# A change to a kernel

A Trainium2 kernel in Tile. Each change is traced through the code before it is run; then its result is given, and at the end why.

## The inputs

From the reference program:

~~~python
D_MODEL = 1024
BATCH = 1
SEQ = 1024
DEPTH = 1
HEAD_DIM = 64
FOX_HEADS = 8
FOX_WIDTH = FOX_HEADS * HEAD_DIM
DIFF_HEADS = 4
DIFF_QK_DIM = 64
DIFF_V_DIM = 2 * DIFF_QK_DIM
DIFF_WIDTH = DIFF_HEADS * DIFF_V_DIM
MIX_WIDTH = FOX_WIDTH + DIFF_WIDTH
D_FF = ((8 * D_MODEL + 767) // 768) * 256
BLOCK_Q = 128
EPS = 1e-6
NEG_INF = -1e30
SPLIT_SIZES = (
    FOX_WIDTH,
    FOX_WIDTH,
    FOX_WIDTH,
    FOX_HEADS,
    2 * DIFF_HEADS * DIFF_QK_DIM,
    2 * DIFF_HEADS * DIFF_QK_DIM,
    DIFF_WIDTH,
)
IN_WIDTH = sum(SPLIT_SIZES)
MIX_WIDTH_2 = D_MODEL
POOL_WIDTH = MIX_WIDTH_2 // 2
POOL_WINDOWS = (2, 4, 8, 16)
N_POOL_GROUPS = len(POOL_WINDOWS)
POOL_GROUP = POOL_WIDTH // N_POOL_GROUPS
NA_WIDTH = MIX_WIDTH_2 - POOL_WIDTH
NA_HEAD_DIM = 64
NA_HEADS = NA_WIDTH // NA_HEAD_DIM
GRID_W = 64
WIN_ROWS = 8
WIN_COLS = 16
COL_BLOCK = 16
COL_BAND = 2 * WIN_COLS
N_COL_BLOCKS = GRID_W // COL_BLOCK
D_FF_2 = 4 * D_MODEL
IN_WIDTH_2 = POOL_WIDTH + 3 * NA_WIDTH
def setup_inputs(seed=0):
    out = dict(first_inputs(seed))
    for name, value in second_inputs(seed + 1).items():
        if name != "x":
            out[name + "_2"] = value
    return out
def setup_inputs(seed=0):
    import zlib
    import numpy as np
    out = dict(_drawn_inputs(seed))
    spreads = {}
    factors = {'lambda_k1': 3.017,
     'lambda_q2': 3.182,
     'diff_norm_g': 4.685,
     'ffn_norm_g': 4.048,
     'norm_mix_g_2': 4.786,
     'norm_mlp_g_2': 3.349,
     'final_g_2': 2.875}
    for name, (base, spread) in spreads.items():
        noise = np.random.default_rng([zlib.crc32(name.encode()), seed]).standard_normal(out[name].shape)
        drawn = base * np.exp(spread * noise) if base else spread * noise
        out[name] = __import__('jax').numpy.asarray(drawn.astype(out[name].dtype))
    for name, factor in factors.items():
        out[name] = (out[name] * factor).astype(out[name].dtype)
    return out
~~~

## The kernel

This version passes the check below. Parts that the changes do not touch are left out, as marked.

~~~python
from contextlib import ExitStack
import numpy as np
import concourse.bass as bass
import concourse.tile as tile
from concourse import mybir
from concourse.masks import make_identity
from concourse._compat import with_exitstack
F32 = mybir.dt.float32
F32R = mybir.dt.float32r
AF = mybir.ActivationFunctionType
ALU = mybir.AluOpType
PSUM = bass.MemoryType.PSUM
DRAM = bass.MemoryType.DRAM
P = 128
NT = 8
NK = 8
S = 1024
EPS = 1e-6
NEG = -1e30
LAM_INIT = 0.2
BIG = 3.0e38
def f32(ap):
    return ap.bitcast(F32)
class Weights:
    def __init__(self, k, raw_pool, depth):
        self.k, self.raw_pool, self.depth = k, raw_pool, depth
        self.todo, self.loaded = [], []
        self.pool_low = False
    def add(self, aps):
        self.todo += aps
    def prefetch(self, depth=None):
        while self.todo and len(self.loaded) < (depth or self.depth):
            ap = self.todo.pop(0)
            n = ap.shape[-1]
            raw = self.raw_pool.tile([P, 2112], F32, tag="raw", name="raw")
            self.k.nc.sync.dma_start(raw[:, :n], ap)
            self.loaded.append((raw, n))
    def ring(self, *pools):
        self.slots = [p for p, n in pools for _ in range(n)]
    def get(self):
        self.prefetch(1)
        raw, n = self.loaded.pop(0)
        out, m = [], n // 2
        for k in range(2):
            pool = self.slots.pop(0)
            self.slots.append(pool)
            h = pool.tile([P, max(m, 1024)], F32R, tag="wh", name="wh")
            l = pool.tile([P, max(m, 1024)], F32R, tag="wl", name="wl")
            self.k.split(h[:, :m], l[:, :m], raw[:, k * m:(k + 1) * m], self.pool_low)
            out.append((h[:, :m], l[:, :m]))
        self.prefetch()
        return out
class Kern:
    def __init__(self, tc, ctx, a):
        self.tc, self.nc, self.a = tc, tc.nc, a
        nc = self.nc
        self.const = ctx.enter_context(tc.tile_pool(name="const", bufs=1))
        self.raw = ctx.enter_context(tc.tile_pool(name="rawp", bufs=2))
        self.sm = ctx.enter_context(tc.tile_pool(name="small", bufs=8))
        self.ps = ctx.enter_context(tc.tile_pool(name="ps", bufs=4, space=PSUM))
        self.dram = ctx.enter_context(tc.tile_pool(name="scr", bufs=1, space=DRAM))
        self.ident = self.const.tile([P, P], F32, name="ident")
        make_identity(nc, self.ident)
        self.mhalf = self.const.tile([P, 1], F32, name="mhalf")
        nc.vector.memset(self.mhalf, -0.5)
        self.w = Weights(self, self.raw, 2)
    def one(self):
        return self.ps.tile([P, 512], F32, tag="one", name="one", bufs=8)
    def stat(self, n=1):
        return self.sm.tile([P, n], F32, tag=f"st{n}", name="st")
    def split(self, h, l, src, pool=False):
        self.nc.scalar.activation(h, src, AF.Copy)
        (self.nc.gpsimd if pool else self.nc.vector).tensor_tensor(l, src, f32(h), ALU.subtract)
    def rstd(self, ss, width):
        v = self.stat()
        self.nc.vector.tensor_scalar(v, ss, 1.0 / width, EPS, ALU.mult, ALU.add)
        r = self.stat()
        self.nc.gpsimd.tensor_tensor(r, v, self.mhalf, ALU.pow)
        return r
    def rms(self, y, x, g, out=None, width=1024):
        ss = self.stat()
        self.nc.scalar.activation(y, x, AF.Square, accum_out=ss)
        r = self.rstd(ss, width)
        self.nc.vector.scalar_tensor_tensor(y if out is None else out, x, r, g, ALU.mult, ALU.mult)
    def gain(self, pool, i, name):
        g = pool.tile([P, 1024], F32, tag=name, name=name, bufs=1)
        self.nc.sync.dma_start(g, self.a["gains"][i:i + 1, :].partition_broadcast(P))
        return g
    def to_act(self, y, t):
        nc = self.nc
        actH, actL = self.act
        for b in range(2):
            ps = self.one()
            for j in range(4):
                k = 4 * b + j
                nc.tensor.transpose(ps[:, j * P:(j + 1) * P], y[:, k * P:(k + 1) * P], self.ident)
            v = ps.rearrange("p (k t) -> p k t", t=P)
            self.split(actH[:, 4 * b:4 * b + 4, t * P:(t + 1) * P],
                       actL[:, 4 * b:4 * b + 4, t * P:(t + 1) * P], v)
    def act_tiles(self, pool):
        aH = pool.tile([P, NK, S], F32R, name="actH")
        aL = pool.tile([P, NK, S], F32R, name="actL")
        self.act = (aH, aL)
        return aH, aL
    def proj_T(self, ps, w, cols, half, part=None):
        aH, aL = self.act
        n = 0
        for j in range(2):
            wH, wL = (y.rearrange("p (k c) -> p k c", k=4) for y in w[j])
            for w_, ac in ((wH, aH), (wH, aL), (wL, aH)):
                for k in range(4):
                    if part is None or n // 8 == part:
                        self.nc.tensor.matmul(ps, lhsT=w_[:, k, cols:cols + P],
                                              rhs=ac[:, 4 * j + k, half * 512:half * 512 + 512],
                                              start=(n == 0), stop=(n == 23))
                    n += 1
    def proj_tok(self, ps, w, t):
        aH, aL = self.act
        n = 0
        for j in range(2):
            wH, wL = (y.rearrange("p (k c) -> p k c", k=4) for y in w[j])
            for w_, ac in ((wH, aH), (wL, aH), (wH, aL)):
                for k in range(4):
                    self.nc.tensor.matmul(ps, lhsT=ac[:, 4 * j + k, t * P:(t + 1) * P], rhs=w_[:, k, :],
                                          start=(n == 0), stop=(n == 23))
                    n += 1
    def down(self, x, ops, t):
        nc = self.nc
        dst = [self.one(), self.one()]
        n, last = 0, 12 * len(ops) - 2
        for aH, aL, w in ops:
            for kk in range(2):
                wH, wL = w[kk]
                for a_, w_ in ((aH, wH), (aH, wL), (aL, wH)):
                    for h in range(2):
                        nc.tensor.matmul(dst[h], lhsT=a_[:, kk, t * P:(t + 1) * P],
                                         rhs=w_[:, h * 512:(h + 1) * 512],
                                         start=(n < 2), stop=(n >= last))
                        n += 1
        for h, p_ in enumerate(dst):
            xs = x[:, t, h * 512:(h + 1) * 512]
            nc.vector.tensor_tensor(xs, p_, xs, ALU.add)
    @staticmethod
    def weave(main, fill, reserve=0.0, lead=0.0):
        pt, ft = sum(m[1] for m in main) - lead, sum(c for _, c in fill) - reserve
        fill, pd, fd, nf = list(fill), -lead, 0.0, 0
        def one():
            nonlocal fd, nf
            g, c = fill.pop(0)
            g()
            fd += c
            nf += 1
        for f, c, *need in main:
            while need and nf < need[0]:
                one()
            f()
            pd += c
            while fill and fd / ft < pd / pt and fd < ft:
                one()
        while fill:
            one()
    def qk(self, qh, ql, khl, nk):
        out = []
        for c in range(0, nk, 512):
            w = min(512, nk - c)
            ps = self.one()[:, :w]
            self.nc.tensor.matmul(ps, lhsT=qh, rhs=khl[:, c:c + w], start=True, stop=False)
            self.nc.tensor.matmul(ps, lhsT=ql, rhs=khl[:, c:c + w], start=False, stop=True)
            out.append(ps)
        return out
    def softmax_exp(self, banks, bias, e):
# ... lines 172 to 184 left out
    def load_qk(self, pool, qd, kd, hd, bufs):
        nc = self.nc
        qh = pool.tile([P, S], F32R, tag="qh", name="qh", bufs=bufs)
        ql = pool.tile([P, S], F32R, tag="ql", name="ql", bufs=bufs)
        khl = pool.tile([P, S], F32R, tag="khl", name="khl", bufs=bufs)
        e = slice(hd * 64, (hd + 1) * 64)
        for j in range(2):
            h = slice(j * 64, (j + 1) * 64)
            nc.sync.dma_start(f32(khl)[h], kd[j, e])
            nc.sync.dma_start(f32(qh)[h], qd[0, e])
            nc.sync.dma_start(f32(ql)[h], qd[1, e])
        return qh, ql, khl
    def load_v(self, pool, vd, c0, n):
        nc = self.nc
        out = []
        kts = 1024 // n
        for j in range(NT // kts):
            v = pool.tile([P, 1024], F32R, tag="v", name="v", bufs=4)
            v = v.rearrange("p (t c) -> p t c", c=n)
            nc.sync.dma_start(f32(v), vd[:, j * kts:(j + 1) * kts, c0:c0 + n])
            out += [v[:, k, :] for k in range(kts)]
        return out
    def transposes(self, pool, pair, g):
        nc = self.nc
        out = []
        for m in range(g + 1):
            ps = self.one()
            n = 0
            for kt in (2 * m, 2 * m + 1):
                for q in range(2):
                    if kt > 2 * g + q:
                        continue
                    nc.tensor.transpose(ps[:, n * P:(n + 1) * P], pair[q][:, kt * P:(kt + 1) * P], self.ident)
                    n += 1
            ph = pool.tile([P, 512], F32R, tag="pth", name="pth", bufs=4)
            pl = pool.tile([P, 512], F32R, tag="ptl", name="ptl", bufs=4)
            self.split(ph[:, :n * P], pl[:, :n * P], ps[:, :n * P])
            out.append((ph, pl))
        return out
    def head_out(self, pool, dst, ps, odd, n, view=None):
        nc = self.nc
        lo, hi = (64, 0) if odd else (0, 64)
        tmp = pool.tile([P, n], F32, tag="htmp", name="htmp", bufs=1)
        nc.scalar.activation(tmp[lo:lo + 64, :], ps[hi:hi + 64, :n], AF.Copy)
        a, b = ps[lo:lo + 64, :n], tmp[lo:lo + 64, :]
        if view:
            a, b = view(a), view(b)
        nc.vector.tensor_tensor(dst, a, b, ALU.add)
    def evac_qk(self, pool, ps, scale):
        nc = self.nc
        h = pool.tile([P, 512], F32R, tag="sh", name="sh")
        l = pool.tile([P, 512], F32R, tag="sl", name="sl")
        nc.scalar.activation(h, ps, AF.Copy, scale=scale)
        nc.vector.scalar_tensor_tensor(l, ps, scale, f32(h), ALU.mult, ALU.subtract)
        return h, l
    def norm_load(self, pool, gi):
        nc = self.nc
        xt, ys = [None] * NT, [None] * NT
        def load(t):
            xt[t] = pool.tile([P, S], F32, tag="e", name="xt", bufs=6)
            nc.sync.dma_start(xt[t], self.a["x"][t * P:(t + 1) * P, :])
        load(0)
        g = pool.tile([P, S], F32, tag="bias", name="gmix")
        nc.sync.dma_start(g, self.a["gains"][gi:gi + 1, :].partition_broadcast(P))
        load(1)
        self.w.prefetch(1)
        def norm(t):
            if t + 2 < NT:
                load(t + 2)
            ys[t] = pool.tile([P, S], F32, tag="b", name="y")
            self.rms(ys[t], xt[t], g)
        return norm, lambda t: self.to_act(ys[t], t)
    def block1_mix(self, enter_x):
        nc, tc, a = self.nc, self.tc, self.a
        mxd = [self.dram.tile([P, S], F32, name=f"mx{i}") for i in range(8)]
        vd = [self.dram.tile([P, NT, 512], F32, name=f"vd{i}") for i in range(4)]
        qd = [self.dram.tile([2, P, S], F32, name=f"q{i}") for i in range(8)]
        kd = [self.dram.tile([2, P, S], F32, name=f"k{i}") for i in range(8)]
        cd = self.dram.tile([8, S], F32, name="cd")
        pieces = [a["wv0"], a["wv"][0], a["wqk"][0], a["wqk"][1]]
        pieces += [{"v": lambda i: a["wv"][i - 1], "f": lambda i: a["wqk"][i], "d": lambda i: a["wqk"][4 + i]}[k](i)
                   for k, i in self.FILL]
        self.w.add(pieces)
        at_ctx = tc.tile_pool(name="att", bufs=2)
        at = at_ctx.__enter__()
        cT = at.tile([P, NT, 8], F32, name="cT", bufs=1)
        lam = at.tile([P, 1], F32, name="lam", bufs=1)
        tri = at.tile([P, P], F32, name="tri", bufs=1)
        gd = at.tile([P, P], F32, name="gd", bufs=1)
        at2_ctx = tc.tile_pool(name="att2", bufs=2)
        with tc.tile_pool(name="act", bufs=1, side="right") as apool, \
                tc.tile_pool(name="w1", bufs=2, side="right") as wp, \
                tc.tile_pool(name="stage", bufs=2, side="right") as st:
            self.act_tiles(apool)
            with tc.tile_pool(name="w1b", bufs=2, side="right") as wpb:
                self.w.ring((wp, 2), (wpb, 2))
                norm, trans = self.norm_load(at, 0)
                w = self.w.get()
                for t in range(NT):
                    norm(t)
                lf = at.tile([P, NT, 8], F32, name="lf", bufs=1)
                for t in range(NT + 2):
                    if t < NT:
                        trans(t)
                    if t == 4:
                        w1 = self.w.get()
                    if t >= 2:
                        self.proj_v(st, w, vd, 0, t - 2, lf)
                nc.sync.dma_start(tri, a["tri"])
                nc.sync.dma_start(gd, a["gd"][0:1, :].partition_broadcast(P))
                nc.vector.tensor_scalar(gd, gd, 1.0 - LAM_INIT, None, ALU.mult)
                self.lambda_(at, lam)
                for t in range(NT):
                    self.proj_v(st, w1, vd, 1, t, lf)
                    if t == 1:
                        finish = self.forget(at, lf, cT, cd)
                    if t == 3:
                        w = self.w.get()
                for n in range(2):
                    for f, _ in self.proj_qk(st, qd, kd, n, w):
                        f()
                    w = None
                    if n == 0:
                        w = self.w.get()
                        finish()
            at2 = at2_ctx.__enter__()
            self.w.ring((wp, 2))
            fill, done = [], {("f", 0): 0, ("f", 1): 0}
            for kind, i in self.FILL:
                if kind == "v":
                    fill += self.proj_v_all(st, vd, i)
                else:
                    fill += self.proj_qk(st, qd, kd, i if kind == "f" else 4 + i)
                done[kind, i] = len(fill)
            fox = lambda i: self.fox_pair(at, at2, i, qd[i], kd[i], vd, cd, cT, tri, mxd[i], done["f", i])
            diff = lambda h: self.diff_head(at, at2, h, qd[4 + h], kd[4 + h], vd, gd, lam, mxd[4 + h], done["d", h])
            units = fox(0) + fox(1) + diff(0) + fox(2) + diff(1) + fox(3) + diff(2) + diff(3)
            steps = self.pipeline(units)
            cut = next(n for n, m in enumerate(steps) if m[2:] and m[2] == len(fill))
            self.weave(steps[:cut], fill)
        x = enter_x()
        steps = [m[:2] for m in steps[cut:]]
        self.weave(steps, self.w_out_early(x, mxd, (0, 1, 2), self.ops), 20.0, 6.0)
        at2_ctx.__exit__(None, None, None)
        at_ctx.__exit__(None, None, None)
        return x, mxd
    FILL = (("v", 2), ("d", 0), ("f", 2), ("d", 1), ("f", 3), ("v", 3), ("d", 2), ("d", 3))
    def proj_v(self, st, w, vd, pc, t, lf=None):
        nc = self.nc
        width = 264 if pc == 0 else 256
        ps = self.one()
        self.proj_tok(ps[:, :width], w, t)
        vt = st.tile([P, 512], F32R, tag="sh", name="vt")
        if pc < 2:
            v4 = vt.rearrange("p (u s e) -> p u s e", u=2, s=4)
            s4 = ps[:, :256].rearrange("p (u s e) -> p u s e", u=2, s=2)
            self.split(v4[:, :, 0:4:3, :], v4[:, :, 1:3, :], s4)
        else:
            v4 = vt.rearrange("p (u s e) -> p u s e", u=2, s=2)
            s4 = ps[:, :256].rearrange("p (u e) -> p u e", u=2)
            self.split(v4[:, :, 0, :], v4[:, :, 1, :], s4)
        nc.sync.dma_start(vd[pc][:, t, :], f32(vt))
        if pc == 0:
            nc.vector.tensor_copy(lf[:, t, :], ps[:, 256:264])
    def proj_v_all(self, st, vd, pc):
        w = []
        def f(t):
            if t == 0:
                w.append(self.w.get())
            self.proj_v(st, w[0], vd, pc, t)
        return [(lambda t=t: f(t), 2.6) for t in range(NT)]
    def proj_qk(self, st, qd, kd, i, w=None):
        nc = self.nc
        state = {"w": w}
        def f(qi, half, part):
            if state["w"] is None:
                state["w"] = self.w.get()
            if part == 0:
                state["ps"] = self.one()
            ps = state["ps"]
            self.proj_T(ps, state["w"], qi * P, half, part)
            if part == 2:
                hl = self.evac_qk(st, ps, 0.125 if qi == 0 else 1.0)
                for x in range(2):
                    nc.sync.dma_start((qd, kd)[qi][i][x, :, half * 512:(half + 1) * 512], f32(hl[x]))
        return [(lambda q=q, h=h, p=p: f(q, h, p), 1.73) for q in range(2) for h in range(2) for p in range(3)]
    def lambda_(self, vp, lam):
        nc, a = self.nc, self.a
        lv_ = vp.tile([P, 256], F32, tag="htmp", name="lv", bufs=1)
        lv = lv_.rearrange("p (a b) -> p a b", a=4)
        nc.sync.dma_start(lv_, a["lams"][0:1, :].partition_broadcast(P))
        prod = vp.tile([P, 64], F32, tag="dt1", name="lprod", bufs=1)
        e = []
        for j in range(2):
# ... lines 379 to 382 left out
            nc.scalar.activation(ex, acc, AF.Exp)
            e.append(ex)
        nc.vector.tensor_tensor(lam, e[0], e[1], ALU.subtract)
        nc.vector.tensor_scalar(lam, lam, LAM_INIT, None, ALU.add)
    def forget(self, at, lfT, cT, cd):
        nc, a = self.nc, self.a
        mk = lambda nm: at.tile([8, S], F32, tag="e", name=nm, bufs=6)
        lf = mk("lf")
        for t in range(0, NT, 4):
            pf = self.one()
            for k in range(4):
                nc.tensor.transpose(pf[:8, k * P:(k + 1) * P], lfT[:, t + k, :], self.ident)
            nc.vector.tensor_copy(lf[:, t * P:(t + 4) * P], pf[:8, :])
        b = at.tile([8, 1], F32, tag="bf", name="bf", bufs=1)
        nc.sync.dma_start(b, a["b_forget"])
        z, u, t1, t2, t3 = mk("z"), mk("u"), mk("t1"), mk("t2"), mk("t3")
        nc.vector.tensor_scalar(z, lf, b, None, ALU.add)
        nc.scalar.activation(u, z, AF.Abs)
        nc.scalar.activation(u, u, AF.Exp, scale=-1.0)
# ... lines 402 to 414 left out
        def finish():
            ps = self.one()
            for t in range(NT):
                nc.tensor.transpose(ps[:, t * 8:t * 8 + 8], u[:, t * P:(t + 1) * P], self.ident[:8, :8])
            nc.vector.tensor_copy(cT.rearrange("p t h -> p (t h)"), ps[:, :64])
        return finish
    GROUPS = (3, 0, 2, 1)
    @staticmethod
    def pipeline(units):
        out = []
        n = len(units)
        get = lambda k, j: units[k][j] if 0 <= k < n and len(units[k]) > j else []
        for k in range(-2, n + 4):
            out += get(k + 2, 4)
            s1, s2, s3, s4 = get(k, 0), get(k - 2, 1), get(k - 3, 2), get(k - 4, 3)
            m = max(1, len(s1) // max(1, len(s3)))
            for j in range(max(len(s1), m * len(s3))):
                out += s1[j:j + 1]
                if j % m == 0:
                    out += s3[j // m:j // m + 1]
            out += s2 + s4
        return out
    def fox_pair(self, at, at2, i, qd, kd, vd, cd, cT, tri, mxd, need):
        nc = self.nc
        units = []
        st = {}
        def load(hd):
            h = 2 * i + hd
            nc_row = at.tile([P, S], F32, tag="bias", name="negc")
            nc.sync.dma_start(nc_row, cd[h:h + 1, :].partition_broadcast(P))
            st[hd] = self.load_qk(at2, qd, kd, hd, 3) + (self.load_v(at2, vd[i // 2], (h % 4) * P, P), nc_row)
        def scores(u, hd, g, q):
            if u["first"] and hd == 0 and q == 0:
                st["mix"] = at2.tile([P, S], F32, tag="mix", name="mix", bufs=1)
# ... lines 449 to 453 left out
            b = at.tile([P, S], F32, tag="b", name="b")
# ... lines 455 to 457 left out
            e = at.tile([P, S], F32, tag="e", name="e", bufs=6)
            r = self.softmax_exp(ps, b[:, :nk], e[:, :nk])
            nc.gpsimd.tensor_scalar(e[:, :nk], e[:, :nk], r, 1.0, ALU.mult, ALU.mult)
            u["e"].append(e)
        def values(u, hd, g):
            v = st[hd][3]
            o = self.one()
            for kt in range(2 * g + 2):
                full = kt < 2 * g + 1
                off = (kt % 2) * 256
                for x in range(2):
                    p_ = u["pts"][kt // 2][x]
                    last = kt == 2 * g + 1 and x == 1
                    nc.tensor.matmul(o[:, :256] if full else o[:, 128:256], lhsT=v[kt],
                                     rhs=p_[:, off:off + (256 if full else 128)],
                                     start=(kt == 0 and x == 0), stop=last)
            self.head_out(at, st["mix"][hd * 64:(hd + 1) * 64, g * 256:(g + 1) * 256], o, hd == 1, 256)
            if hd == 1 and g == self.GROUPS[-1]:
                nc.sync.dma_start(mxd, st["mix"])
        for hd in range(2):
            for g in self.GROUPS:
                u = {"e": [], "first": g == self.GROUPS[0]}
                def trans(u=u, g=g):
                    u["pts"] = self.transposes(at2, u["e"], g)
                qc = lambda q: 0.12 * (2 * g + q + 1)
                units.append(([(lambda u=u, hd=hd, g=g, q=q: scores(u, hd, g, q), qc(q)) for q in range(2)],
                              [(trans, 0.11 * (4 * g + 3))],
                              [(lambda u=u, hd=hd, g=g: values(u, hd, g), 0.22 * (2 * g + 2))],
                              [], [(lambda hd=hd: load(hd), 0.0, need)] if u["first"] else []))
        return units
    def diff_head(self, at, at2, h, qd, kd, vd, gd, lam, mxd, need):
        nc = self.nc
        units = []
        st = {}
        def load():
            st["al"] = at.tile([P, S], F32, tag="bias", name="alibi")
            nc.sync.dma_start(st["al"], self.a["alibi"][:, h, :])
            st["qk"] = [self.load_qk(at2, qd, kd, c, 3) for c in range(2)]
            st["v"] = self.load_v(at2, vd[2 + h // 2], (h % 2) * 256, 256)
        def scores(u, g, q, c):
            if u["first"] and q == 0 and c == 0:
                st["mix"] = at2.tile([P, S], F32, tag="mix", name="mix", bufs=1)
# ... lines 500 to 504 left out
            if c == 0:
                e = at.tile([P, S], F32, tag="e", name="e", bufs=6)
            else:
                e = at.tile([P, S], F32, tag="b", name="e1")
            r = self.softmax_exp(ps, st["al"][:, S - nk:], e[:, :nk])
            if c == 0:
                u["e"].append(e)
                u["r"] = r
            else:
# ... lines 514 to 517 left out
        def values(u, g, q):
            qt = 2 * g + q
            o = self.one()
            for kt in range(qt + 1):
# ... lines 522 to 524 left out
                for x in range(2):
                    nc.tensor.matmul(o[:, :256], lhsT=u["pts"][kt // 2][x][:, n * P:(n + 1) * P], rhs=st["v"][kt],
                                     start=(kt == 0 and x == 0), stop=(kt == qt and x == 1))
            t1 = at.tile([P, P], F32, tag="dt1", name="dt1", bufs=1)
            t2 = at.tile([P, P], F32, tag="dt2", name="dt2", bufs=4)
# ... lines 530 to 534 left out
            nc.vector.scalar_tensor_tensor(t2, t1, r, gd, ALU.mult, ALU.mult)
            u["o"].append(t2)
        def turn(u, g):
            tp = self.one()
            for q in range(2):
                nc.tensor.transpose(tp[:, q * P:(q + 1) * P], u["o"][q], self.ident)
            nc.scalar.activation(st["mix"][:, 2 * g * P:(2 * g + 2) * P], tp[:, :256], AF.Copy)
            if g == self.GROUPS[-1]:
                nc.sync.dma_start(mxd, st["mix"])
        for g in self.GROUPS:
            u = {"e": [], "o": [], "first": g == self.GROUPS[0]}
            def trans(u=u, g=g):
                u["pts"] = self.transposes(at2, u["e"], g)
            units.append(([(lambda u=u, g=g, q=q, c=c: scores(u, g, q, c), 0.12 * (2 * g + q + 1))
                           for q in range(2) for c in range(2)],
                          [(trans, 0.11 * (4 * g + 3))],
                          [(lambda u=u, g=g, q=q: values(u, g, q), 0.22 * (2 * g + q + 1)) for q in range(2)],
                          [(lambda u=u, g=g: turn(u, g), 0.22)],
                          [(load, 0.0, need)] if u["first"] else []))
        return units
    def mix_load(self, mxd, c, pool=False):
        m = self.raw.tile([P, 2112], F32, tag="raw", name="mixin")
        m = m[:, :2048].rearrange("p (k t) -> p k t", k=2)
        for kk in range(2):
            self.nc.sync.dma_start(m[:, kk, :], mxd[2 * c + kk])
        mh, ml = self.ahal()
        self.split(mh, ml, m, pool)
        return mh, ml
    def mix_ops(self, mxd, c):
        return self.mix_load(mxd, c) + (self.w.get(),)
    def w_out(self, x, mxd, cs):
        ops = {}
        def f(c, t):
            if t == 0:
                ops[c] = self.mix_ops(mxd, c)
            self.down(x, [ops[c]], t)
        return [(lambda c=c, t=t: f(c, t), 2.6) for c in cs for t in range(NT)]
    def w_out_early(self, x, mxd, cs, ops):
        def f(c, t):
            if c == cs[0] and t == 0:
                for k in cs[:2]:
                    ops[k] = self.mix_load(mxd, k, True)
            if t == 0:
                ops[c] += (self.w.get(),)
            if t == 4 and c + 1 not in ops:
                ops[c + 1] = self.mix_load(mxd, c + 1, True)
            self.down(x, [ops[c]], t)
        return [(lambda c=c, t=t: f(c, t), 2.6) for c in cs for t in range(NT)]
    def ahal(self):
        return (self.ap.tile([P, 2, S], F32R, tag="ah", name="ah"),
                self.ap.tile([P, 2, S], F32R, tag="al", name="al"))
    def down_norm(self, pool, x, ops, gains, names, lag=3, final=None):
        gs = [self.gain(pool, i, n) for i, n in zip(gains, names)]
        ys = []
        def trans(t):
            if final is None:
                self.to_act(ys[t], t)
        for t in range(NT):
            self.down(x, ops, t)
            if len(gs) > 1:
                y = pool.tile([P, S], F32, tag="y", name="y")
                self.rms(y, x[:, t, :], gs[0], out=x[:, t, :])
            y = pool.tile([P, S], F32, tag="y", name="y")
            self.rms(y, x[:, t, :], gs[-1])
            ys.append(y)
            if final is not None:
                self.nc.sync.dma_start(final[t * P:(t + 1) * P, :], y)
            if t >= lag:
                trans(t - lag)
        return [lambda t=t: trans(t) for t in range(NT - lag, NT)]
    def ffn(self, x, n_f, gated, tail):
        nc, tc = self.nc, self.tc
        with tc.tile_pool(name="tf", bufs=2) as tp:
            pend = None
            nch = n_f // 2
            for c in range(nch):
                ah, al = self.ahal()
                ws = [self.w.get()]
                if gated:
                    ws.append(self.w.get())
                order = [(kk, half) for kk in range(2) for half in range(2)]
                if c == 0:
                    order = [(0, 0), (1, 0), (0, 1), (1, 1)]
                for n, (kk, half) in enumerate(order):
                    sl = slice(half * 512, half * 512 + 512)
                    f = tp.tile([P, 512], F32, tag="f", name="f")
                    m = tp.tile([P, 512], F32, tag="m", name="m")
# ... lines 622 to 632 left out
                    self.split(ah[:, kk, sl], al[:, kk, sl], m)
                    if c == 0 and n < 2:
                        for g in tail[n * 2:n * 2 + 2]:
                            g()
                if c == nch - 1:
                    return [pend + (self.w.get(),), (ah, al, self.w.get())]
                if pend:
                    op = pend + (self.w.get(),)
                    for t in range(NT):
                        self.down(x, [op], t)
                pend = (ah, al)
    def block2_mix(self, x, mxd, tail, st, w_out_start):
        nc, tc, a = self.nc, self.tc, self.a
        vnd = self.dram.tile([4, 64, 4, 1024], F32, name="vn")
        qd = [self.dram.tile([2, P, S], F32, name=f"nq{i}") for i in range(4)]
        kd = [self.dram.tile([2, P, S], F32, name=f"nk{i}") for i in range(4)]
        with tc.tile_pool(name="na", bufs=2, side="right") as at:
            for pc in range(2):
                w = self.w.get()
                for t in range(NT):
                    if pc == 0 and t >= NT - len(tail):
                        tail[t - (NT - len(tail))]()
                    ps = self.one()
                    self.proj_tok(ps[:, :256], w, t)
                    vt = st.tile([P, 512], F32R, tag="sh", name="vt")
                    v4 = vt.rearrange("p (u s e) -> p u s e", u=2, s=4)
                    s4 = ps[:, :256].rearrange("p (u s e) -> p u s e", u=2, s=2)
                    self.split(v4[:, :, 0:4:3, :], v4[:, :, 1:3, :], s4)
                    for r in range(2):
                        nc.sync.dma_start(vnd[t // 2, :, (t % 2) * 2 + r, pc * 512:(pc + 1) * 512],
                                          f32(vt)[r * 64:(r + 1) * 64])
            for i in range(2):
                for f, _ in self.na_proj(at, st, qd, kd, i):
                    f()
            units, fill = [], []
            for i in range(4):
                units += self.na_pair(at, i, qd[i], kd[i], vnd, mxd[4 + i])
            for i in (2, 3):
                fill += self.na_proj(at, st, qd, kd, i)
            more, last = self.pool_mix(at, st, mxd)
            fill += more
            first = []
            def w_out(t):
                if t == 0:
                    first.append(w_out_start())
                self.down(x, first, t)
            fill += [(lambda t=t: w_out(t), 2.6) for t in range(NT)]
            fill.insert(len(fill) - 3, last)
            self.weave(self.pipeline(units), fill, 3.0)
    def na_proj(self, at, st, qd, kd, i):
        nc = self.nc
        state = {"w": None}
        def f(qi, half, part):
            if state["w"] is None:
                state["w"] = self.w.get()
            if part == 0:
                state["ps"] = self.one()
            ps = state["ps"]
            self.proj_T(ps, state["w"], qi * P, half, part)
            if part < 2:
                return
            h = st.tile([P, 512], F32R, tag="sh", name="sh")
            l = st.tile([P, 512], F32R, tag="sl", name="sl")
            f = at.tile([P, 512], F32, tag="ws", name="sf", bufs=1)
            if qi == 0:
                fv = f.rearrange("p (j r c) -> p r j c", j=4, r=8)
                pv = ps.rearrange("p (r j c) -> p r j c", r=8, j=4)
                nc.scalar.activation(fv, pv, AF.Copy, scale=0.125)
            else:
                fv = f.rearrange("p (g c r) -> p g r c", g=2, r=4)
                pv = ps.rearrange("p (g r c) -> p g r c", g=2, r=4)
                nc.scalar.activation(fv, pv, AF.Copy)
            self.split(h, l, f)
            for x, sx in ((0, h), (1, l)):
                d, src = (qd, kd)[qi][i][x], f32(sx)
                if qi == 0:
                    d = d.rearrange("e (j f c) -> e j f c", j=4, f=2)[:, :, half, :]
                    src = src.rearrange("e (j c) -> e j c", j=4)
                else:
                    d = d[:, half * 512:(half + 1) * 512]
                nc.sync.dma_start(d, src)
        return [(lambda q=q, h=h, p=p: f(q, h, p), 1.73) for q in range(2) for h in range(2) for p in range(3)]
    def na_pair(self, at, i, qd, kd, vnd, mxd):
        nc = self.nc
        units = []
        st = {}
        def load(hd):
            if hd == 0:
                st["mix"] = at.tile([P, S], F32, tag="mix", name="mix", bufs=2)
            st[hd] = self.load_qk(at, qd, kd, hd, 2)
        def scores(u, hd, j):
            if j == 0:
                load(hd)
            h = 2 * i + hd
            qh, ql, khl = st[hd]
            kv = khl.rearrange("p (g c r) -> p g c r", g=4, c=64)
            b0 = (0, 8, 24, 32)[j]
            bias = at.tile([P, 2, 384], F32, tag="nbias", name="nbias")
            nc.sync.dma_start(bias.rearrange("p a b -> p (a b)"), self.a["nab"][h, j])
            u["v"] = at.tile([P, 4, P], F32R, tag="nv", name="nv", bufs=3)
            nc.sync.dma_start(f32(u["v"]), vnd[:, b0:b0 + 32, :, h * P:(h + 1) * P].rearrange("g c r e -> (c r) g e"))
            e = u["e"] = at.tile([P, 2, 384], F32, tag="ne", name="ne", bufs=3)
            for hf in range(2):
                sl = slice(j * 256 + hf * P, j * 256 + hf * P + P)
                mv = kv[:, hf:hf + 3, b0:b0 + 32, :].rearrange("p g c r -> p g (c r)")
                dst = self.one()[:, :384]
                nc.tensor.matmul(dst, lhsT=qh[:, sl], rhs=mv, start=True, stop=False)
                nc.tensor.matmul(dst, lhsT=ql[:, sl], rhs=mv, start=False, stop=True)
                r = self.softmax_exp([dst], bias[:, hf, :], e[:, hf, :])
                nc.gpsimd.tensor_scalar(e[:, hf, :], e[:, hf, :], r, 1.0, ALU.mult, ALU.mult)
        def trans(u):
            u["pts"] = []
            for blocks in (((0, 1), (1, 0), (0, 2), (1, 1)), ((0, 0), (1, 2))):
                tp = self.one()
                n = len(blocks) * P
                for m, (hf, kb) in enumerate(blocks):
                    nc.tensor.transpose(tp[:, m * P:(m + 1) * P], u["e"][:, hf, kb * P:(kb + 1) * P], self.ident)
                ph = at.tile([P, n], F32R, tag=f"nph{n}", name="nph", bufs=n // 256)
                pl = at.tile([P, n], F32R, tag=f"npl{n}", name="npl", bufs=n // 256)
                self.split(ph, pl, tp[:, :n])
                u["pts"].append((ph, pl))
        def values(u, hd, j):
            o = self.one()
            plan = [(1, 0, 0, 256, 0), (2, 0, 256, 256, 0), (0, 1, 0, 128, 0), (3, 1, 128, 128, 128)]
            for m, (g, s, off, n, col) in enumerate(plan):
                for x in range(2):
                    nc.tensor.matmul(o[:, col:col + n], lhsT=u["v"][:, g, :], rhs=u["pts"][s][x][:, off:off + n],
                                     start=(m == 0 and x == 0), stop=(m == 3 and x == 1))
            mix = st["mix"]
            dst = mix[hd * 64:(hd + 1) * 64].rearrange("p (r jj c) -> p r jj c", jj=4, c=16)[:, :, j, :]
            self.head_out(at, dst, o, hd == 1, 256, view=lambda t: t.rearrange("p (r c) -> p r c", c=16))
            if hd == 1 and j == 3:
                nc.sync.dma_start(mxd, mix)
        for hd in range(2):
            for j in range(4):
                u = {}
                units.append(([(lambda u=u, hd=hd, j=j: scores(u, hd, j), 0.65)],
                              [(lambda u=u: trans(u), 0.65)],
                              [(lambda u=u, hd=hd, j=j: values(u, hd, j), 0.87)]))
        return units
    def pool_mix(self, at, st, mxd):
        nc, a = self.nc, self.a
        wf = at.tile([P, 512], F32, tag="ws", name="wpf", bufs=1)
        nc.sync.dma_start(wf, a["wpool"])
        wh = at.tile([P, 512], F32R, name="wph", bufs=1)
        wl = at.tile([P, 512], F32R, name="wpl", bufs=1)
        self.split(wh, wl, wf)
        psc = at.tile([P, 4], F32, name="psc", bufs=1)
        nc.sync.dma_start(psc, a["pscale"])
        rc = at.tile([P, 64], F32, name="rc", bufs=1)
        nc.sync.dma_start(rc, a["rcount"].partition_broadcast(P))
        state = {}
        def proj(g, half, part):
            if g % 2 == 0 and half == 0 and part == 0:
                state["w"] = self.w.get()
            if half == 0 and part == 0:
                u = state["u"] = at.tile([P, 1040], F32, tag="u", name="u", bufs=1)
# ... lines 790 to 800 left out
            s = at.tile([P, 1040], F32, tag="ws", name="ws", bufs=1)
# ... lines 802 to 809 left out
            edge = at.tile([P, 16], F32, tag="edge", name="edge")
# ... lines 811 to 820 left out
            for half in range(2):
                mh = st.tile([P, 512], F32R, tag="sh", name="pmh")
                ml = st.tile([P, 512], F32R, tag="sl", name="pml")
                self.split(mh, ml, um[:, half * 512:half * 512 + 512])
                state["hl"].append((mh, ml))
        def mixg(g):
            mix = at.tile([P, S], F32, tag="mix", name="mix", bufs=2)
            for half in range(2):
                sl = slice(half * 512, half * 512 + 512)
                mh, ml = state["hl"][half]
                ps = self.one()
                for n, (w_, m2) in enumerate(((wh, mh), (wh, ml), (wl, mh))):
                    nc.tensor.matmul(ps, lhsT=w_[:, g * P:(g + 1) * P], rhs=m2, start=(n == 0), stop=(n == 2))
                nc.scalar.activation(mix[:, sl], ps, AF.Copy, scale=psc[:, g:g + 1])
            nc.sync.dma_start(mxd[g], mix)
        out = []
        for g in range(4):
            steps = [(lambda g=g, h=h, p=p: proj(g, h, p), 1.73) for h in range(2) for p in range(3)]
            if g:
                steps.insert(5, (lambda g=g: mixg(g - 1), 1.3))
            out += steps
        return out, (lambda: mixg(3), 1.3)
    def run(self, out):
        nc, tc, a = self.nc, self.tc, self.a
        ex = ExitStack()
        ex.enter_context(tc.manual_schedule(engines={mybir.EngineType.PE}))
        def enter_x():
            xp = ex.enter_context(tc.tile_pool(name="xres", bufs=1, side="right"))
            wH = ex.enter_context(tc.tile_pool(name="wH", bufs=3, side="right"))
            self.app = tc.tile_pool(name="ahal", bufs=2, side="right")
            self.ap = self.app.__enter__()
            self.w.ring((wH, 3))
            self.wH, self.w.pool_low = wH, True
            x = xp.tile([P, NT, S], F32, name="x")
            for t in range(NT):
                nc.sync.dma_start(x[:, t, :], a["x"][t * P:(t + 1) * P, :])
            self.w.add([a["wo"][i] for i in range(4)])
            self.w.depth, self.ops = 1, {}
            return x
        x, mxd = self.block1_mix(enter_x)
        gu, dn = [a["wgu"][i] for i in range(22)], [a["wdn"][i] for i in range(11)]
        wl = gu[:2]
# ... lines 863 to 865 left out
        st2 = ex.enter_context(tc.tile_pool(name="st2", bufs=2))
        wH = self.wH
        actp = tc.tile_pool(name="act2", bufs=1)
        self.act_tiles(actp.__enter__())
        with tc.tile_pool(name="nf", bufs=3) as npool:
            ops = [self.ops[3] + (self.w.get(),)]
            self.w.depth, self.w.pool_low = 2, False
            with tc.tile_pool(name="wX", bufs=1) as wX:
                self.w.ring((wH, 3), (wX, 1))
                tail = self.down_norm(npool, x, ops, [1], ["gffn"])
                ops = self.ffn(x, 22, True, tail)
                self.w.add([a["w2"][i] for i in range(8)])
                tail = self.down_norm(npool, x, ops, [2, 3], ["gfin", "gmix2"])
        self.app.__exit__(None, None, None)
        self.w.ring((wH, 3))
        mxd2 = [self.dram.tile([P, S], F32, name=f"my{i}") for i in range(8)]
        def w_out_start():
            actp.__exit__(None, None, None)
            self.ap = ex.enter_context(tc.tile_pool(name="ahal2", bufs=2))
            wX2 = ex.enter_context(tc.tile_pool(name="wX2", bufs=1))
            self.w.ring((wH, 3), (wX2, 1))
            self.w.add([a["wo2"][i] for i in range(4)])
            up, dn = [a["wup2"][i] for i in range(16)], [a["wdn2"][i] for i in range(16)]
            wl = up[:1]
            for c in range(15):
                wl += up[c + 1:c + 2] + [dn[c]]
            self.w.add(wl + [dn[15]])
            return self.mix_ops(mxd2, 0)
        self.block2_mix(x, mxd2, tail, st2, w_out_start)
        self.act_tiles(ex.enter_context(tc.tile_pool(name="act3", bufs=1, side="right")))
        with tc.tile_pool(name="nf2", bufs=3) as npool:
            for f, _ in self.w_out(x, mxd2, (1, 2)):
                f()
            ops = [self.mix_ops(mxd2, 3)]
            tail = self.down_norm(npool, x, ops, [4], ["gmlp"])
            ops = self.ffn(x, 32, False, tail)
            self.down_norm(npool, x, ops, [5], ["gfinal"], final=out)
        ex.close()
@with_exitstack
def body(ctx: ExitStack, tc: tile.TileContext, out, a):
    Kern(tc, ctx, a).run(out)
def _pieces(w, cols):
    w = w[:, cols]
    return w.reshape(8, P, w.shape[1]).transpose(1, 0, 2).reshape(P, -1)
def _down(w):
    n = w.shape[0] // 256
    return w.reshape(n, 2, P, w.shape[1]).transpose(0, 2, 1, 3).reshape(n, P, -1)
# ... lines 913 to 931 left out
def _layouts(i):
    A = {k: np.asarray(v) for k, v in i.items()}
# ... lines 934 to 946 left out
    o["gd"] = A["diff_norm_g"].reshape(1, 128)
    o["wo"] = _down(A["w_out"][0])
    g, u = A["w_gate"][0], A["w_up"][0]
    gu = np.concatenate([g.reshape(1024, 22, 1, 128), u.reshape(1024, 22, 1, 128)], axis=2).reshape(1024, -1)
# ... lines 951 to 967 left out
    t = ar(S)
    cnt = lambda k: np.clip(t - k // 2 + k, 0, S) - np.clip(t - k // 2, 0, S)
    rc = [np.float32(1) / cnt(k).astype(np.float32) for k in (2, 4, 8, 16)]
    o["rcount"] = np.concatenate([np.concatenate([r[:8], r[-8:]]) for r in rc])
    return {k: np.ascontiguousarray(v, dtype=np.float32) for k, v in o.items()}
def kernel(**inputs):
    import concourse.bacc as _bacc
    import concourse.tile as _tile
    from concourse.bass_utils import run_bass_kernel_spmd as _run
    nc = _bacc.Bacc("TRN2", target_bir_lowering=False, num_devices=1, dynamic_dma_scratch_size=1024)
    arrays, args = {}, {}
    for name, a in _layouts(inputs).items():
        arrays[f"in_{name}_dram"] = a
        args[name] = nc.dram_tensor(f"in_{name}_dram", a.shape, mybir.dt.from_np(a.dtype), kind="ExternalInput").ap()
    out = nc.dram_tensor("out_0_dram", (S, 1024), F32, kind="ExternalOutput").ap()
# ... lines 983 to 987 left out
~~~

## The check

Each version is built for the chip and then run in the instruction-level simulator with its race detector on. The run must end, and the outputs must be finite and agree with the reference within bounds. A version can fail by a data race, a semaphore race, a deadlock, NaN or inf, wrong values, a read of memory that it has not written, or a refusal by the build. The simulator fills memory that was never written with NaN and refuses most reads of bytes that still belong to an earlier tile. Tile gives a tile its slot at its first write; tiles of one tag take their slots in the order in which the code first writes them, while other ready work may be reordered; a deadlock over slots is found when the kernel is built.

## Change 1, to the kernel above

~~~diff
--- before.py
+++ after.py
@@ -19,6 +19,11 @@
 NEG = -1e30
 LAM_INIT = 0.2
 BIG = 3.0e38
+LAG = 2
+LEAD1 = 10.0
+LEAD2 = 12.0
+RES2 = 6.0
+WAIT3 = 10.0
 def f32(ap):
     return ap.bitcast(F32)
 class Weights:
@@ -247,10 +252,11 @@
         g = pool.tile([P, S], F32, tag="bias", name="gmix")
         nc.sync.dma_start(g, self.a["gains"][gi:gi + 1, :].partition_broadcast(P))
         load(1)
+        load(2)
         self.w.prefetch(1)
         def norm(t):
-            if t + 2 < NT:
-                load(t + 2)
+            if t + 3 < NT:
+                load(t + 3)
             ys[t] = pool.tile([P, S], F32, tag="b", name="y")
             self.rms(ys[t], xt[t], g)
         return norm, lambda t: self.to_act(ys[t], t)
@@ -278,18 +284,22 @@
             self.act_tiles(apool)
             with tc.tile_pool(name="w1b", bufs=2, side="right") as wpb:
                 self.w.ring((wp, 2), (wpb, 2))
+                self.w.depth, self.w.pool_low = 1, True
                 norm, trans = self.norm_load(at, 0)
-                w = self.w.get()
                 for t in range(NT):
                     norm(t)
+                    if t == 1:
+                        w = self.w.get()
+                self.w.depth = 2
                 lf = at.tile([P, NT, 8], F32, name="lf", bufs=1)
-                for t in range(NT + 2):
+                for t in range(NT + LAG):
                     if t < NT:
                         trans(t)
-                    if t == 4:
+                    if t == 5:
                         w1 = self.w.get()
-                    if t >= 2:
-                        self.proj_v(st, w, vd, 0, t - 2, lf)
+                        self.w.pool_low = False
+                    if t >= LAG:
+                        self.proj_v(st, w, vd, 0, t - LAG, lf)
                 nc.sync.dma_start(tri, a["tri"])
                 nc.sync.dma_start(gd, a["gd"][0:1, :].partition_broadcast(P))
                 nc.vector.tensor_scalar(gd, gd, 1.0 - LAM_INIT, None, ALU.mult)
@@ -321,10 +331,10 @@
             units = fox(0) + fox(1) + diff(0) + fox(2) + diff(1) + fox(3) + diff(2) + diff(3)
             steps = self.pipeline(units)
             cut = next(n for n, m in enumerate(steps) if m[2:] and m[2] == len(fill))
-            self.weave(steps[:cut], fill)
+            self.weave(steps[:cut], fill, 0.0, -LEAD1)
         x = enter_x()
         steps = [m[:2] for m in steps[cut:]]
-        self.weave(steps, self.w_out_early(x, mxd, (0, 1, 2), self.ops), 20.0, 6.0)
+        self.weave(steps, self.w_out_early(x, mxd, (0, 1, 2), self.ops), RES2, LEAD2)
         at2_ctx.__exit__(None, None, None)
         at_ctx.__exit__(None, None, None)
         return x, mxd
@@ -573,7 +583,7 @@
         def f(c, t):
             if c == cs[0] and t == 0:
                 for k in cs[:2]:
-                    ops[k] = self.mix_load(mxd, k, True)
+                    ops[k] = self.mix_load(mxd, k)
             if t == 0:
                 ops[c] += (self.w.get(),)
             if t == 4 and c + 1 not in ops:
@@ -672,11 +682,8 @@
             more, last = self.pool_mix(at, st, mxd)
             fill += more
             first = []
-            def w_out(t):
-                if t == 0:
-                    first.append(w_out_start())
-                self.down(x, first, t)
-            fill += [(lambda t=t: w_out(t), 2.6) for t in range(NT)]
+            fill += [(lambda: first.append(w_out_start()), WAIT3)]
+            fill += [(lambda t=t: self.down(x, first, t), 2.6) for t in range(NT)]
             fill.insert(len(fill) - 3, last)
             self.weave(self.pipeline(units), fill, 3.0)
     def na_proj(self, at, st, qd, kd, i):
~~~

### Trace

1. The hunks in order.
 - Constants: `LAG`, `LEAD1`, `LEAD2`, `RES2`, `WAIT3` at module level.
 - `norm_load`: one more `xt` load ahead (tag "e", `bufs=6`).
 - `block1_mix` start: `depth` 1 then 2, `pool_low` True then False; first `w.get()` moved into the norm loop at t == 1, second from t == 4 to t == 5 (tags "raw", "wh", "wl").
 - First `weave`: lead −10.
 - Second `weave`: reserve 20 to 6, lead 6 to 12 (orders `w_out_early` against attention; DRAM tiles `mx0`..`mx7`, tag "raw", "ah", "al").
 - `w_out_early`: first two `mix_load` calls lose `True` (low half on VectorE).
 - `block2_mix`: `w_out_start` becomes its own fill item of cost 10.

2. Constants. Each name is read only inside methods, after module load. The values are plain numbers, and `LAG` 2 repeats the old `NT + 2` and `t - 2`. Closed.

3. `norm_load`. Calls are load(0), load(1), load(2), then `if t + 3 < NT: load(t + 3)`. Trip t=0 loads 3, t=4 loads 7, and t=5..7 load nothing, so all of 0..7 are loaded once. At `norm(0)`, tiles 0..3 exist; tile 6 is the first to reuse a slot, after `rms` 0 has read tile 0. That load is traced in `norm(3)`, after `rms` 0. No cycle. Each `xt[t]` is written before `rms(ys[t], xt[t], g)`.

4. Weights. `prefetch(1)` in `norm_load` loads piece 0. At t == 1 `get()` pops it, splits it, and `prefetch()` at depth 1 loads piece 1 into the second "raw" slot. At t == 5 `get()` pops piece 1, then depth 2 loads pieces 2 and 3, each after the split that frees its slot. Does `w` exist before its first read? `proj_v` first runs at t = 2 of the second loop, after the norm loop has ended; `w1` is read only in the third loop.
 The ring is [wp, wp, wpb, wpb]: `w` takes both wp, `w1` both wpb, and the third get takes wp after all eight `proj_v` of piece 0 are traced. With `pool_low` True the subtraction goes to GpSimd: `l`, `raw` and `f32(h)` are all SBUF. The Trainium skill says GpSimd has no PSUM access; no PSUM operand is present. The flag returns to False at t == 5, before later gets. Closed.

5. First `weave`, lead −10: `pt` is the sum plus 10 and `pd` starts at 10, so fill runs earlier. Fill writes `vd`, `qd`, `kd`; attention reads them after `need` items. Running a producer earlier only moves writes ahead of the reads. `while need and nf < need[0]` still forces the rest. The ring (wp, 2) is consumed by fill items in their own order. No new hazard in DRAM.

6. Second `weave`. Which DRAM tiles does the fill read, and when does attention write them? In `w_out_early`, c=0, t=0 loads 0 and 1, hence `mxd[0..3]` (fox). `if t == 4 and c + 1 not in ops` fires at c=1 (index 12, `mxd[4]`, `mxd[5]`) and at c=2 (index 20, `self.dram` tiles `mxd[6]`, `mxd[7]`). `mxd[7]` belongs to `diff(3)`, and it is written only by `if g == self.GROUPS[-1]: nc.sync.dma_start(mxd, st["mix"])` in `turn`. The last unit has g=1, so that is the last main step of all: in `pipeline`, k = n+3 contributes only `s4` = turn of unit n−1.

7. Old order by hand. Fill has 24 items of 2.6, total 62.4. With reserve 20, `ft` = 42.4. The inner loop requires `fd < ft`; 16 items give 41.6, a 17th runs, 44.2 stops it. Indices 0..16 at most run inside the loop; index 20 runs in the final `while fill`, after the last `turn`. The old reserve is what kept the read behind the write.

8. New order. `ft` = 62.4 − 6 = 56.4. Main cost from `cut` on:
 - `cut` is the load of `diff(3)`, placed at k = idx−2.
 - `diff(3)`: scores 0.12·36·2 = 8.64, trans 0.11·36 = 3.96, values 0.22·36 = 7.92, turns 0.88; 21.4.
 - Left over from before: scores of the last two units of `diff(2)`, 2.64 + 1.68 = 4.32; its four trans 3.96; values 7.92 plus the last fox unit's 0.88; turns 0.88; 17.96.
 - Total about 39.36; minus lead 12 gives `pt` about 27.36.

9. Index 20 runs when `fd` = 20·2.6 = 52.0 and 52.0/56.4 = 0.922 < `pd`/`pt`, that is `pd` above 25.23, with less than about 2.13 of main left. The tail of main is: k = n+2, values 0.66 and 0.88 and turn of unit n−2 0.22; k = n+3, last turn 0.22. After the steps of k = n+1, 1.98 remains, so `pd` is 25.38 and the ratio 0.928. Index 20 therefore runs there, before the last values and before the last turn.

10. Could an error in the cost sum save it? Immediately before the last turn 0.22 remains, so the ratio is 1 − 0.22/`pt`. It is above 0.922 for any `pt` over 2.82; 27 is far above. `fd` of 52.0 is also under `ft` 56.4. The order is fixed in Python, on every run. The lines left out near `scores` and `values` do not enter these costs, which stand in the printed `units.append`.

11. Effect: `self.nc.sync.dma_start(m[:, kk, :], mxd[2 * c + kk])` with c=3, kk=1 reads `mx7` in program order before its only write. Tile derives dependencies from program order, so the later write is ordered behind this read and no edge makes the read wait. `mx7` is a fresh DRAM tile with its own name, never written before. The read meets unwritten bytes. `mx6`, written by the last turn of `diff(2)`, is traced earlier, at k = idx+3, so it is sound.

12. `mix_load(mxd, k)` without `True`: the subtraction is on VectorE, with "raw" and `mh` in SBUF and `ml` out. Legal. `ops[1]` still exists before t = 0 of c = 1.

13. `block2_mix`. `w_out_start` runs after all `more`, whose last `proj` is the last reader of the act tiles, so `actp.__exit__` keeps its place. `mix_ops(mxd2, 0)` reads `my0` and `my1`, written by `mixg(0)` and `mixg(1)` in `more`. `first` is filled before the first `down`. `last` still sits before the last three `down` items. Sound.

14. Weighing. One fault stands: index 20 of the fill reads `mx7` before the final `turn` writes it, certain on every schedule. NaN or wrong values would only be its consequence; a build-time complaint about reading an unwritten tile is less likely. The forecast is a read of memory never written.

Verdict before the run: it reads memory that it has not written, or goes out of bounds (chance of passing: 3 in 100).

### Result

The version produced NaN or inf.

~~~text
NonfiniteError: mx7_85 has 131072 nan elements, 100%
~~~

## Trying a fix

Steps 9 and 11 found it: fill item 20 loads `mx7` before the last `turn` writes it. The message's 131072 NaN elements are all 128 x 1024 of `mx7_85`. `RES2` exposed it; a repair must keep that load behind the last `turn`, and delaying only the loads preserves `RES2`.

~~~diff
--- before.py
+++ after.py
@@ -587,5 +587,5 @@
             if t == 0:
                 ops[c] += (self.w.get(),)
-            if t == 4 and c + 1 not in ops:
+            if t == 7 and c + 1 not in ops:
                 ops[c + 1] = self.mix_load(mxd, c + 1, True)
             self.down(x, [ops[c]], t)
~~~

The `mx7` load moves to item 23, before which `fd` is 59.8, above `ft` at 56.4, so only the final `while fill` reaches it, after every main step. The `mx4`/`mx5` load moves to item 15, still before item 16 uses it. The order of "raw" tiles among the weight loads and the "ah"/"al" order stay the same, so no new slot cycle is expected. A hidden fault in another hunk is the remaining risk. Chance of passing: 90 in 100.

The patched version passed the check.

The run confirms that moving the loads to `t == 7` closes the fault; the patched version was not run on a chip. It cures it: item 23 lies outside the woven part for this `RES2`, whatever the main costs. It gives up prefetch distance, also for `mx4` and `mx5`, whose load at item 12 was already sound. The hold rests on item costs and the reserve: a reserve below 2.6 could expose item 23 again.

## Why change 1 failed

The rule that decides is program order. Tile makes a DRAM load wait for a store that the code issues earlier, and a load issued before the tile's only store gets no wait. The passing kernel has the same weak point: there the reserve of 20, not a dependency, kept the load behind the last `turn`. By the code, a chip would read whatever DRAM held and add the products of it to `x` (not run). The rule comes from how Tile derives its waits, and the simulator's NaN fill shows it here.

The trace in hindsight. Steps 6 to 11 decided it, and their numbers hold. One point differs: step 14 forecast a read of unwritten memory and wrote that NaN or wrong values "would only be its consequence", while the run reported it as NaN.

The result fits step 10's answer that an error in the cost sum could not save the order. Steps 3, 4, 12 and 13 are consistent with the patched version, which keeps those edits and passes, though no run tested them alone. The finding did not rest on left-out lines; the step costs are printed.

To carry over. When a change retunes the reserve, the lead or an item cost that interleaves two instruction lists, recompute where each read of a tile lands relative to the write whose data it needs: a read issued before that write in program order gets no wait for it.
